# A change to a kernel

A Trainium2 kernel in raw Bass. Each change is traced through the code before it is run; then its result is given, and at the end why.

## The inputs

From the reference program:

~~~python
D_MODEL = 1024
BATCH = 1
SEQ = 256
DEPTH = 2
CONV_WIDTH = D_MODEL // 2
CONV_HEAD_DIM = 64
N_CONV_HEADS = CONV_WIDTH // CONV_HEAD_DIM
CONV_K = 3
SSM_WIDTH = D_MODEL - CONV_WIDTH
SSM_GROUP = 16
SSM_GROUPS = SSM_WIDTH // SSM_GROUP
SSM_STATE = 64
MIX_WIDTH = CONV_WIDTH + SSM_WIDTH
IN_COLS = 3 * CONV_WIDTH + SSM_WIDTH
D_FF = ((8 * D_MODEL // 3 + 127) // 128) * 128
PLE_DIM = 256
EPS = 1e-6
DT_MIN = 1e-3
DT_MAX = 1e-1
kernel_name = "hymba_style_conv_s5_macaron_trunk"
~~~

The reference program's inputs, by name, type and shape:

~~~text
x: float32 [1, 256, 1024]
p: float32 [2, 1, 256, 256]
ffn1_norm: float32 [2, 1024]
ffn1_w_gate: float32 [2, 1024, 2816]
ffn1_w_up: float32 [2, 1024, 2816]
ffn1_w_down: float32 [2, 2816, 1024]
mix_norm: float32 [2, 1024]
w_in: float32 [2, 1024, 2048]
conv_w: float32 [2, 3, 512]
conv_b: float32 [2, 512]
ssm_A_re: float32 [2, 32, 64]
ssm_A_im: float32 [2, 32, 64]
ssm_B_re: float32 [2, 32, 64, 16]
ssm_B_im: float32 [2, 32, 64, 16]
ssm_C_re: float32 [2, 32, 16, 64]
ssm_C_im: float32 [2, 32, 16, 64]
ssm_D: float32 [2, 32, 16]
ssm_log_dt: float32 [2, 32]
glu_w: float32 [2, 512, 512]
glu_b: float32 [2, 512]
conv_out_norm: float32 [2, 512]
ssm_out_norm: float32 [2, 512]
w_out: float32 [2, 1024, 1024]
ffn2_norm: float32 [2, 1024]
ffn2_w_gate: float32 [2, 1024, 2816]
ffn2_w_up: float32 [2, 1024, 2816]
ffn2_w_down: float32 [2, 2816, 1024]
ple_norm: float32 [2, 1024]
ple_w_gate: float32 [2, 1024, 1024]
ple_w_proj: float32 [2, 256, 1024]
final_norm: float32 [1024]
~~~

## The kernel

This version passes the check below. Parts that the changes do not touch are left out, as marked.

~~~python
import itertools
import math
from contextlib import ExitStack
import concourse.bass as bass
from concourse import mybir
F32 = mybir.dt.float32
F32R = mybir.dt.float32r
I32 = mybir.dt.int32
ALU = mybir.AluOpType
ACT = mybir.ActivationFunctionType
P = 128
D = 1024
SEQ = 256
DEPTH = 2
NT = SEQ // P
# ... lines 16 to 18 left out
FF = 2816
FC = 256
NFC = FF // FC
PLE = 256
# ... lines 23 to 37 left out
U_PROJ = U_FFN2 + 3 * NFC
# ... lines 39 to 49 left out
TWO_PI_2 = 0.0019350051879882812
TWO_PI_3 = 2 * math.pi - TWO_PI_1 - TWO_PI_2
GELU_C = math.sqrt(2 / math.pi)
GELU_B = math.sqrt(0.044715)
# ... lines 54 to 60 stand in the diff
GLU_BANKS = (6, 7, 1, 0)
Z_BANKS = (1, 0)
# ... lines 63 to 69 stand in the diff
def trunk(nc, x, p, ffn1_norm, ffn1_w_gate, ffn1_w_up, ffn1_w_down, mix_norm, w_in, conv_w, conv_b,
          ssm_A_re, ssm_A_im, ssm_B_re, ssm_B_im, ssm_C_re, ssm_C_im, ssm_D, ssm_log_dt, glu_w, glu_b,
          conv_out_norm, ssm_out_norm, w_out, ffn2_norm, ffn2_w_gate, ffn2_w_up, ffn2_w_down,
          ple_norm, ple_w_gate, ple_w_proj, final_norm, out):
    with ExitStack() as ctx:
        def sb(name, shape, dt=F32):
            return ctx.enter_context(nc.sbuf_tensor(name, shape, dt))
        def sem(name):
            return ctx.enter_context(nc.semaphore(name))
        ps = ctx.enter_context(nc.psum_tensor("ps", [P, 8, 512], F32))
# ... lines 80 to 82 left out
        xres = sb("xres", [P, NT, D])
        uH = sb("uH", [P, KD, SEQ], F32R)
        uL = sb("uL", [P, KD, SEQ], F32R)
        tsq = sb("tsq", [P, 512])
        hTH = sb("hTH", [P, 2, SEQ], F32R)
        hTL = sb("hTL", [P, 2, SEQ], F32R)
        hTf = sb("hTf", [P, 2, SEQ])
        pTH = sb("pTH", [P, 2, SEQ], F32R)
        pTL = sb("pTL", [P, 2, SEQ], F32R)
# ... lines 92 to 95 left out
        pnat = sb("pnat", [P, NT, PLE])
        ident = sb("ident", [P, P])
        ones = sb("ones", [P, P])
        ssq = sb("ssq", [P, NT])
        ssqf = sb("ssqf", [P, 5])
        ms = sb("ms", [P, NT])
        rs = sb("rs", [P, NT])
        ms_y = sb("ms_y", [P, 2, NT])
        rs_y = sb("rs_y", [P, 2, NT])
# ... lines 105 to 110 left out
        sil = bufB[:, 0:512].rearrange("p (t c) -> p t c", t=NT)
        hid = bufB[:, 512:1024].rearrange("p (t c) -> p t c", t=NT)
        hidb = bufB[:, 512:1024].rearrange("p (t k c) -> p t k c", t=NT, k=2)
        hTb = hTf[:].rearrange("p k (t n) -> p t k n", t=NT)
# ... lines 115 to 120 stand in the diff
        dlT = bufA[:, 0:1024]
        sqy = bufA[:, 0:1024].rearrange("p (i n) -> p i n", i=NCH)
        t1 = bufA[:, 0:1024]
        cy = bufA[:, 1024:2048].rearrange("p (i n) -> p i n", i=NCH)
        vv = sb("vv", [P, NCH, SEQ + 2])
        ctmp = sb("ctmp", [P, SEQ])
# ... lines 127 to 132 left out
        dtmp = pnat[:].rearrange("p t d -> p (t d)").rearrange("p (b c) -> p b c", b=NB)
# ... lines 134 to 148 left out
        cnat = regT[:, 0:1024].rearrange("p (r q d c) -> p r q d c", r=2, q=4, d=2)
# ... lines 150 to 158 left out
        u4q = bufB[:, :].rearrange("p (i q c) -> p i q c", i=NCH, q=4)
        yg = lambda h: (ps[:, 6:8, 0:256], ps[:, 2:4, 0:256])[h]
        yq = lambda h: yg(h).rearrange("p g (k q c) -> p g q k c", k=T, q=4)
        by_group = lambda a: a.rearrange("p (g x) -> p g x", g=2)
# ... lines 163 to 169 stand in the diff
        wl_quarter = sem("wl_quarter")
        wh_done, wl_half, wl_done, wt_used = sem("wh_done"), sem("wl_half"), sem("wl_done"), sem("wt_used")
        x_ld = [sem(f"x_ld{t}") for t in range(NT)]
        vec0_ld, vec_ld, bc_ld, fin_ld, stored = (sem(n) for n in ("vec0_ld", "vec_ld", "bc_ld", "fin_ld", "stored"))
        consts = sem("consts")
        pv_full, pvt_ps, pvt_done = sem("pv_full"), sem("pvt_ps"), sem("pvt_done")
        pvt0_ps, pvt0_done = sem("pvt0_ps"), sem("pvt0_done")
        x_ready = sem("x_ready")
        xt_ps, uha_done, uhd_done, ul_done = sem("xt_ps"), sem("uha_done"), sem("uhd_done"), sem("ul_done")
# ... lines 179 to 185 stand in the diff
        kt_ps, kt_done = sem("kt_ps"), sem("kt_done")
        kc_ps, kc_done, kc_full, taps_done = sem("kc_ps"), sem("kc_done"), sem("kc_full"), sem("taps_done")
        rsx_done, ems_done, z_out, u4a_done, u4d_done = (
            sem("rsx_done"), sem("ems_done"), sem("z_out"), sem("u4a_done"), sem("u4d_done"))
        du_ps, dle_done = sem("du_ps"), sem("dle_done")
        diag_done, rsb_ps, rsb_done, us_done = sem("diag_done"), sem("rsb_ps"), sem("rsb_done"), sem("us_done")
        c_out, cv_done = sem("c_out"), sem("cv_done")
        dl_ps, rot_in, scan_done, rot_out, s_done, y_ps = (
            sem("dl_ps"), sem("rot_in"), sem("scan_done"), sem("rot_out"), sem("s_done"), sem("y_ps"))
        convd_done, sq_done, sqs_done, st_ps, msy_done, rsy_done = (
            sem("convd_done"), sem("sq_done"), sem("sqs_done"), sem("st_ps"), sem("msy_done"),
            sem("rsy_done"))
        yh_done, yl_done, xa_done = sem("yh_done"), sem("yl_done"), sem("xa_done")
        ysq_done, cub_done, tanh_done, zg_done = sem("ysq_done"), sem("cub_done"), sem("tanh_done"), sem("zg_done")
        zt_ps, ze_done, zgh_done, zgl_done, s0_done = (
            sem("zt_ps"), sem("ze_done"), sem("zgh_done"), sem("zgl_done"), sem("s0_done"))
        glu_h0, th2_done, yy_done = sem("glu_h0"), sem("th2_done"), sem("yy_done")
        pp_done, gate_done, gx_done = sem("pp_done"), sem("gate_done"), sem("gx_done")
        pool_link, dve_link, fin_done, passed = sem("pool_link"), sem("dve_link"), sem("fin_done"), sem("passed")
        fin_x, fin_part, fin_ms, fin_act, last_half = sem("fin_x"), sem("fin_part"), sem("fin_ms"), sem("fin_act"), sem("last_half")
        PER_SLOT = UNITS // SLOTS
        FFN_BASE = (U_FFN1, U_FFN2)
# ... lines 208 to 224 left out
        def low_at(l, m, q, k):
            nth = (0, 2, 1, 3)[q] if l + m == 0 else q
            return l * 64 + 16 * m + 4 * nth + k + 1
        def by_tensor(l, f, i):
            return l + f == 0 and isinstance(i, int) and i == 0
# ... lines 230 to 234 left out
        def vectors(engine, l, part=slice(None)):
            rows = [(V_NORM[0], ffn1_norm), (V_NORM[1], mix_norm), (V_NORM[2], ffn2_norm), (V_NORM[3], ple_norm),
                    (V_CB, conv_b), (V_GB, glu_b), (V_GA, conv_out_norm), (V_GS, ssm_out_norm)]
            views = [(pvec[row:row + v.shape[1] // P, :], vec(v, l)) for row, v in rows]
            views.append((pvec[V_CW:V_CW + 3 * NCH, :], conv_w[bass.ds(l, 1)].rearrange("o j (k p) -> (o j k) p", p=P)))
            for row, v in ((V_AR, ssm_A_re), (V_AI, ssm_A_im)):
                views.append((pvec[row:row + NB, :], v[bass.ds(l, 1)].rearrange("o (b g) p -> (o b) (g p)", g=2)))
            views.append((ldt[V_LDT:V_LDT + NB, :], ssm_log_dt[bass.ds(l, 1)].rearrange("o (b g) -> (o b) g", g=2)))
            views.append((pvec[V_D:V_D + NB, 96:128], ssm_D[bass.ds(l, 1)].rearrange("o (b g) h -> (o b) (g h)", g=2)))
            for dst, src in views[part]:
                engine.dma_start(dst, src).then_inc(vec_ld, 16)
        def early_load(engine, n, g, k, done, width=1):
            w = (ffn1_w_gate, ffn1_w_up)[g]
            dst = raw[:, n, :].rearrange("p (k g c) -> p k g c", k=4, g=2)[:, k:k + width, g, :]
            src = w[0, n * 4 * P:(n + 1) * 4 * P, 0:FC].rearrange("(k p) c -> p k c", p=P)[:, k:k + width, :]
            engine.dma_start(dst, src).then_inc(done, 16)
        @block.sync
        def _(sp):
            sp.dma_start(xres[:, 0, 0:512], x[0, 0:P, 0:512]).then_inc(x_half_ld, 16)
            for k in range(3):
                early_load(sp, 0, 0, k, quarter_ld[0][k])
# ... lines 256 to 268 stand in the diff
                for dst, src in halves:
                    sp.dma_start(dst, src).then_inc(ld[slot], 16)
            def rows(slot, w2d, row):
                v = w2d[bass.ds(row, 2 * P), :].rearrange("(k p) n -> p k n", p=P)
                return [(raw[:, slot, k * D:(k + 1) * D], v[:, k, :]) for k in range(2)]
            def gate_up(slot, wg, wu, col, part):
                dst = raw[:, slot, :].rearrange("p (k g c) -> p k g c", k=4, g=2)
                return [(dst[:, :, g, :], w[part * 512:(part + 1) * 512, bass.ds(col, FC)].rearrange("(k p) c -> p k c", p=P))
                        for g, w in enumerate((wg, wu))]
            def ffn(l, base, wg, wu, wd, then=None, later=(), middle=None, after=None):
                def chunk(i, parts):
                    for part in parts:
                        slot = (base - 1 + part) % SLOTS
                        unit(l, i * 3 + (base - 1 + part), slot, gate_up(slot, wg, wu, i * FC, part))
                def back(i):
                    slot = (base + 1) % SLOTS
                    unit(l, i * 3 + (base + 1), slot, rows(slot, wd, (i - 1) * FC))
                for part in range(2):
                    slot = (base + part) % SLOTS
                    halves = gate_up(slot, wg, wu, 0, part)
# ... lines 289 to 294 stand in the diff
                if middle:
                    middle()
                back(1)
                if after:
# ... lines 299 to 305 left out
                with sp.Fori(first, NFC) as i:
                    chunk(i, (0, 1))
                    back(i)
                n = base + 3 * NFC - 1
                unit(l, n, n % SLOTS, rows(n % SLOTS, wd, (NFC - 1) * FC))
            def at(w, l):
                return w[bass.ds(l, 1)].rearrange("o a b -> (o a) b")
# ... lines 313 to 322 stand in the diff
            def next_vectors(l):
                sp.wait_ge(pvt_done, l)
                vectors(sp, l)
            for l in range(DEPTH):
# ... lines 327 to 336 left out
                unit(l, U_WOUT_A0, U_WOUT_A0 % SLOTS, rows(U_WOUT_A0 % SLOTS, at(w_out, l), 0))
                unit(l, U_WOUT_A1, U_WOUT_A1 % SLOTS, rows(U_WOUT_A1 % SLOTS, at(w_out, l), 2 * P))
                for j in range(2):
# ... lines 340 to 346 stand in the diff
                    n = U_GATE + j
                    unit(l, n, n % SLOTS, rows(n % SLOTS, at(ple_w_gate, l), j * 2 * P))
            sp.wait_ge(x_ready, DEPTH * 16 + 12)
            sp.dma_start(regT[:, 0:D], final_norm.partition_broadcast(P)).then_inc(fin_ld, 16)
            for t in range(NT):
                if t == 0:
                    sp.wait_ge(fin_act, 1)
                    sp.dma_start(out[0, 0:P, 0:512], pp[:, 0, 0:512]).then_inc(stored, 16)
                sp.wait_ge(fin_done, t + 1)
                sp.dma_start(out[0, t * P:(t + 1) * P, 512:1024], pp[:, t, 512:1024]).then_inc(stored, 16)
            sp.wait_ge(stored, 16 * 4)
        @block.scalar
        def _(act):
            nc.scalar.preload_act_table_set("silu_and_others")
            def split(l, n, slot, load, between=None):
                act.wait_ge(ld[slot], (l * PER_SLOT + load) * 32)
                act.wait_ge(wt_used, l * UNITS + n + 1)
                for a in range(2):
# ... lines 365 to 367 left out
                    nc.scalar.activation(wH[:, slot, w], raw[:, slot, w], ACT.Copy).then_inc(wh_done, 1)
# ... lines 369 to 380 left out
            def last_squares(n):
                t, lo, hi = PIECES[n]
                act.wait_ge(x_ready, DEPTH * 16 + 16 + n + 1)
# ... lines 384 to 387 left out
            def norm_H(l, m, q):
                assert rounded_by(l, m, q) == "act"
                t, h = q // 2, q % 2
                if l + m > 0:
                    act.wait_ge(pvt_done, l + 1)
# ... lines 393 to 405 left out
            def mixer_norm(l):
# ... lines 407 to 410 left out
                for g in range(2):
                    nc.scalar.activation(kcf.rearrange("p (x g c) -> p g x c", g=2, c=GRP)[:, g],
                                         ps[:, g, 0:256].rearrange("p (x c) -> p x c", c=GRP), ACT.Copy).then_inc(kt_done, 1)
# ... lines 414 to 417 left out
                nc.scalar.activation(kcf, ps[:, 0, :], ACT.Copy).then_inc(kc_done, 1)
                E_turned(l, 0, 2)
                def diagonals():
                    for t in range(NT):
                        act.wait_ge(rsx_done, l * 2 + (t + 1))
                        nc.scalar.activation(diag[:, t, :], ident[:], ACT.Copy, scale=rs[:, t:t + 1]).then_inc(diag_done, 1)
                split_at(l, U_IN + 2, diagonals)
                act.wait_ge(rsb_ps, l + 1)
                nc.scalar.activation(rsb[:], ps[:, 4, 0:SEQ], ACT.Copy).then_inc(rsb_done, 1)
                if l not in EI_EARLY:
                    E_turned(l, 1, 0)
            def E_turned(l, r, b):
# ... lines 430 to 432 left out
                nc.scalar.activation((ETr, ETi)[r][:, 4 * b:4 * b + 4, :],
                                     ps[:, E_BANKS[r][b], :].rearrange("p (b c) -> p b c", b=4),
                                     ACT.Copy).then_inc(et_done, 1)
            def silu(l, f, i, unit_b, t):
                if t == 0:
                    act.wait_ge(gu_t0, l * (2 * NFC) + i + (f * NFC + 1))
# ... lines 439 to 447 left out
            def hidden_H(l, f, i):
                src = ps[:, 6, :].rearrange("p (k n) -> p k n", k=2) if by_tensor(l, f, i) else hTf[:]
                act.wait_ge(ht_turned, l * (2 * NFC) + i + (f * NFC + 1))
                if not (isinstance(i, int) and i == 0):
                    act.wait_ge(wt_used, used(l, i * 3 + (FFN_BASE[f] + 1)))
                nc.scalar.activation(hTH[:], src, ACT.Copy).then_inc(hh_done, 1)
            def last_hidden_H(l, f):
                act.wait_ge(ht_turned, l * (2 * NFC) + (f + 1) * NFC)
                for t in range(NT):
                    if t == 0:
                        act.wait_ge(down_t0, l * 2 + (f + 1))
                    else:
                        act.wait_ge(wt_used, used(l, FFN_BASE[f] + 3 * NFC - 2))
                        act.wait_ge(hl_done, l * (2 * NFC + 2) + (f + 1) * (NFC + 1) - 1)
# ... lines 462 to 467 stand in the diff
            def c_turned(l, r):
                act.wait_ge(ct_ps, l * 2 + (r + 1))
                for g in range(2):
                    src = ps[64 * g:64 * g + 64, TURNED[r], :].rearrange("p (b g h) -> p b g h", b=NB, g=2)
# ... lines 472 to 480 stand in the diff
                    def first_silu():
                        act.wait_ge(rs_done, 1)
                        silu(0, 0, 0, 1, 0)
                    split_at(0, 2, first_silu)
                    split_at(0, 3, lambda: silu(0, 0, 0, 1, 1))
                else:
                    act.wait_ge(rs_done, rs_at(l, 2 * f))
                    silus(l, f, 0, base + 1, lambda: split_at(l, base + 3))
                if f == 1 and l + 1 < DEPTH:
                    vectors_turned(l + 1, 0)
                def step(i, split_first=False):
                    if not split_first:
                        hidden_H(l, f, i - 1)
                    for part in range(3):
                        if part == 2:
                            silus(l, f, i, i * 3 + base)
                        u = base + 1 + part
                        inside = split_first and part == 1 and l > 0
                        split(l, i * 3 + u, u % SLOTS, i + (u // SLOTS + 1), (lambda: (c_turned(l, 0), c_turned(l, 1))) if inside else None)
                        if part == 0 and split_first:
                            hidden_H(l, f, i - 1)
# ... lines 502 to 510 stand in the diff
                last_hidden_H(l, f)
            def split_y(l, k, gain):
                src = (cy, zgT)[k]
                if k == 0:
                    act.wait_ge(wt_used, used(l, U_IN + 7))
                for i in range(NCH):
# ... lines 517 to 520 left out
                    nc.scalar.activation(uH[:, y_at(k, i), :], src[:, i, :], ACT.Copy,
# ... lines 522 to 525 left out
            def mixer(l):
                def drive_in(h):
                    act.wait_ge(us_done, l * 2 + (h + 1))
                    for n in range(UA[h]):
                        s, q = n % 4, n // 4
                        nc.scalar.activation(u4q[32 * s:32 * s + 32, 2 * h:2 * h + 2, q, :], zq(h)[32 * q:32 * q + 32, :, :, s],
                                             ACT.Copy).then_inc(u4a_done, 1)
                def drive_evac(h):
# ... lines 534 to 536 left out
                    for n in range(2):
                        nc.scalar.activation(dlT[:, 512 * n:512 * n + 512], ps[:, 2 + 2 * n + h, :], ACT.Copy).then_inc(dle_done, 1)
                def place_taps(k):
                    for s in range(T - k):
                        nc.scalar.activation(taps[32 * s:32 * s + 32, :, 32 * (s + k):32 * (s + k) + 32],
                                             kc[32 * (3 - k):32 * (3 - k) + 32], ACT.Copy).then_inc(taps_done, 1)
# ... lines 543 to 554 left out
                def gelu_evac(h):
                    act.wait_ge(zt_ps, l * 2 + (h + 1))
                    nc.scalar.activation(zgq[:, h], ps[:, 4 + h, :].rearrange("p (k e c) -> p k e c", k=T, e=2),
                                         ACT.Copy, scale=0.5).then_inc(ze_done, 1)
                def gelu_H(h):
# ... lines 560 to 563 left out
                    nc.scalar.activation(dst, zgT[:, 2 * h:2 * h + 2, :], ACT.Copy).then_inc(zgh_done, 1)
# ... lines 565 to 571 left out
                act.wait_ge(kc_full, l + 1)
# ... lines 573 to 579 left out
                act.wait_ge(pvt_done, l + 1)
                nc.scalar.activation(hgb[:], pvT[:, l, V_GB:V_GB + NCH], ACT.Copy, scale=0.5).then_inc(hgb_done, 1)
# ... lines 582 to 611 left out
            def embedding(l):
                for q in range(4):
                    act.wait_ge(wt_used, used(l, U_PROJ))
                    nc.scalar.activation(pp[:, q // 2, (q % 2) * 512:(q % 2) * 512 + 512],
                                         ps[:, SIDE_BANKS[q], :], ACT.Copy, scale=0.5).then_inc(pp_done, 1)
# ... lines 617 to 661 left out
            def first_norm():
# ... lines 663 to 673 left out
                nc.scalar.activation(pvT[:, 0, 0:KD], ps[:, 7, 0:KD], ACT.Copy).then_inc(pvt0_done, 1)
                act.wait_ge(pvt0_done, 1)
                act.wait_ge(wt_used, 2)
                def weights(n, k):
                    if k < len(quarter_ld[n]):
                        act.wait_ge(quarter_ld[n][k], 32)
                    else:
                        act.wait_ge(ld[n], 32)
                    w = slice(512 * k, 512 * k + 512)
                    nc.scalar.activation(wH[:, n, w], raw[:, n, w], ACT.Copy).then_inc(wh_done, 1)
# ... lines 684 to 704 left out
            def finish(t):
                act.wait_ge(rs_done, 3 * DEPTH + (t + 1))
                act.wait_ge(fin_x, t + 1)
                nc.scalar.activation(pp[:, t, 0:512], pp[:, t, 0:512], ACT.Copy, scale=rs[:, t:t + 1]).then_inc(fin_act, 1)
# ... lines 709 to 712 left out
            for l in range(DEPTH):
# ... lines 714 to 718 left out
                norm(l, 3, U_GATE, U_GATE + 1)
                embedding(l)
        @block.vector
        def _(dve):
# ... lines 723 to 729 stand in the diff
                ins.then_inc(dve_link, 1)
                dve.wait_ge(dve_link, links[0])
            def half_split(l, n, slot, a):
                w = slice(a * UNIT // 2, (a + 1) * UNIT // 2)
                dve.wait_ge(wh_done, l * (2 * UNITS) + n * 2 + (a + 5))
                nc.vector.tensor_tensor(wL[:, slot, w], raw[:, slot, w], wH[:, slot, w].bitcast(F32),
                                        ALU.subtract).then_inc((wl_half, wl_done)[a], 1)
# ... lines 737 to 741 left out
            def high_part(l, m, q):
                t, h = q // 2, q % 2
                if rounded_by(l, m, q) == "dve":
                    if l + m == 0:
                        dve.wait_ge(xt_ps, (None, 3, None, 4)[q])
                    else:
                        dve.wait_ge(pvt_done, l + 1)
# ... lines 749 to 756 left out
            def low_part(l, m, q, k):
# ... lines 758 to 760 left out
                nc.vector.scalar_tensor_tensor(uL[at], ps[:, 2 + q, k * P:(k + 1) * P], pvT[:, l, g:g + 1],
                                               uH[at].bitcast(F32), ALU.mult, ALU.subtract).then_inc(ul_done, 1)
# ... lines 763 to 798 left out
            def hidden(l, f, i, between=None):
                for t in range(NT):
                    if t == 1 and between:
                        between()
                    dve.wait_ge(sil_done, l * (4 * NFC) + i * 2 + (f * 2 * NFC + t + 1))
                    nc.vector.scalar_tensor_tensor(hid[:, t, :], ps[:, t, FC:2 * FC], rs[:, t:t + 1], sil[:, t, :],
                                                   ALU.mult, ALU.mult).then_inc(hid_done, 1)
            def hidden_L(l, f, i):
                dve.wait_ge(hh_done, l * (2 * NFC + 2) + i + (f * (NFC + 1) + 1))
                src = ps[:, 6, :].rearrange("p (k n) -> p k n", k=2) if by_tensor(l, f, i) else hTf[:]
                nc.vector.tensor_tensor(hTL[:], src, hTH[:].bitcast(F32), ALU.subtract).then_inc(hl_done, 1)
# ... lines 810 to 815 left out
            def turn_blocks(l, f, i):
                dve.wait_ge(hid_done, l * (4 * NFC) + i * 2 + (f * 2 * NFC + 2))
# ... lines 818 to 822 left out
            def ffn(l, f):
                base = FFN_BASE[f]
                def between():
                    if f == 0:
                        split_at(l, base + 2)
                    split_at(l, base + 3)
                if l + f == 0:
                    half_split(0, 2, 2, 0)
                    hidden(0, 0, 0, lambda: half_split(0, 2, 2, 1))
                    split_at(0, 3)
                else:
# ... lines 834 to 844 stand in the diff
                    for part in range(3):
                        u = base + 1 + part
                        if part == 2:
                            hidden(l, f, i)
                            if split_first:
                                split(l, i * 3 + u, u % SLOTS)
                            if turned:
                                turn_blocks(l, f, i)
                        if part == 0 and split_first:
# ... lines 854 to 865 stand in the diff
                        turn_Ei(l, s)
                step(NFC - 1, turned=False)
                for t in range(NT):
                    dve.wait_ge(hh_done, l * (2 * NFC + 2) + (f * (NFC + 1) + NFC + t))
# ... lines 870 to 875 stand in the diff
                dve.wait_ge(wt_used, used(l, U_IN + h))
                dve.wait_ge(rsb_done, l * 2 + 1)
                z = ps[:, Z_BANKS[h], :].rearrange("p (i n) -> p i n", i=2)
# ... lines 879 to 890 left out
            def v_evac(l, h):
                dve.wait_ge(wt_used, used(l, U_IN + 3 + 2 * h))
                dve.wait_ge(c_out, l * 2 + (h + 1))
                i = slice(2 * h, 2 * h + 2)
# ... lines 895 to 905 left out
            def rotate_in(l, h):
# ... lines 907 to 916 left out
                nc.vector.tensor_tensor(zi, zi, zb, ALU.subtract).then_inc(rot_in, 1)
# ... lines 918 to 923 left out
            def rotate_out(l, h):
# ... lines 925 to 932 left out
                nc.vector.tensor_tensor(sr, sr, va, ALU.subtract).then_inc(s_done, 1)
                dve.wait_ge(rot_out, l * 8 + (4 * h + 4))
                nc.vector.tensor_tensor(si_, si_, vb, ALU.add).then_inc(s_done, 1)
            def rest_y(l, k, gain):
                src = (cy, zgT)[k]
                for i in range(NCH):
                    dve.wait_ge(yh_done, l * 8 + (4 * k + i + 1))
                    nc.vector.scalar_tensor_tensor(uL[:, y_at(k, i), :], src[:, i, :], pvT[:, l, gain + i:gain + i + 1],
                                                   uH[:, y_at(k, i), :].bitcast(F32), ALU.mult, ALU.subtract).then_inc(yl_done, 1)
# ... lines 942 to 949 left out
            def conv(l, i):
# ... lines 951 to 954 left out
                nc.vector.scalar_tensor_tensor(o, vv[:, i, 0:SEQ], cw(0), o, ALU.mult, ALU.add).then_inc(convd_done, 1)
            def mixer(l):
# ... lines 957 to 968 left out
                def gelu_L(h):
# ... lines 970 to 972 left out
                    nc.vector.tensor_tensor(low, zgT[:, 2 * h:2 * h + 2, :], high.bitcast(F32),
                                            ALU.subtract).then_inc(zgl_done, 1)
# ... lines 975 to 1084 left out
            def weighted(t):
                if t == 0:
                    dve.wait_ge(fin_ld, 16)
                dve.wait_ge(x_ready, DEPTH * 16 + 16 + 2 * t + 1)
                nc.vector.tensor_tensor(pp[:, t, 0:512], xres[:, t, 0:512], regT[:, 0:512], ALU.mult).then_inc(fin_x, 1)
            def last_mean():
                dve.wait_ge(fin_part, 1)
                dve.wait_ge(ssq_done, 8 * DEPTH + 5)
                nc.vector.tensor_tensor(ms[:, 1:2], ms[:, 1:2], ssqf[:, 4:5], ALU.add).then_inc(fin_ms, 1)
            def finish(t):
                dve.wait_ge(rs_done, 3 * DEPTH + (t + 1))
                nc.vector.scalar_tensor_tensor(pp[:, t, 512:1024], xres[:, t, 512:1024], rs[:, t:t + 1], regT[:, 512:1024],
                                               ALU.mult, ALU.mult).then_inc(fin_done, 1)
            def first_norm():
                def low(t, k):
                    dve.wait_ge(first_uh, (k + 1, 5 + (k | 1))[t])
                    at = (slice(None), k, slice(t * P, (t + 1) * P))
                    nc.vector.scalar_tensor_tensor(uL[at], first_turned(t, k), pvT[:, 0, k:k + 1], uH[at].bitcast(F32),
                                                   ALU.mult, ALU.subtract).then_inc(ul_done, 1)
                def weights(n, k):
                    w = slice(512 * k, 512 * k + 512)
                    dve.wait_ge(wh_done, 4 * n + k + 1)
                    nc.vector.tensor_tensor(wL[:, n, w], raw[:, n, w], wH[:, n, w].bitcast(F32),
                                            ALU.subtract).then_inc((wl_quarter, wl_half, wl_quarter, wl_done)[k], 1)
# ... lines 1109 to 1142 left out
        def _(pool):
            g = nc.gpsimd
            g.memset(pvec[:], 0.0).then_inc(consts, 1)
            g.memset(ident[:], 0.0).then_inc(consts, 1)
            pool.wait_ge(consts, 2)
            g.affine_select(out=ident[:], in_=ident[:], compare_op=ALU.not_equal, fill=1.0, base=0,
                            pattern=[[-1, P]], channel_multiplier=1).then_inc(consts, 1)
            g.memset(mhalf[:], -0.5).then_inc(consts, 1)
# ... lines 1151 to 1154 left out
            g.memset(mone[:], -1.0).then_inc(consts, 1)
            for t in range(NCH):
                last = g.memset(vv[:, t, 0:2], 0.0)
            last.then_inc(consts, 1)
            pool.wait_ge(consts, 6)
            links = [0]
            def inv_rms(l, m):
                four = 4.0 if m == 3 else 1.0
                pool.wait_ge(ssq_done, l * 8 + (2 * m + 2))
                pool.sem_inc(passed, 1)
                link(g.tensor_scalar(ms[:], ssq[:], four / D, four * EPS, ALU.mult, ALU.add))
                g.tensor_tensor(rs[:], ms[:], mhalf[:, 0:NT], ALU.pow).then_inc(rs_done, 1)
# ... lines 1167 to 1203 left out
            def spread_steps(l):
                pool.wait_ge(pool_link, links[0])
                pool.wait_ge(vec_ld, (l + 1) * (16 * NPV) - 16)
                g.tensor_copy(pvec[V_LDT:V_LDT + NB, :].rearrange("b (g p) -> b g p", g=2),
                              ldt[V_LDT:V_LDT + NB, :].unsqueeze(2).to_broadcast([NB, 2, ST])).then_inc(pv_full, 1)
            def setup_E(l):
                pool.wait_ge(pvt_done, l + 1)
# ... lines 1211 to 1307 left out
            def setup_G0(l):
                pool.wait_ge(ct_done, l * 4 + 4)
# ... lines 1310 to 1313 left out
            def setup_G(l):
                for k in range(1, T + 1):
                    n_r, n_i = powers[k]
# ... lines 1317 to 1323 stand in the diff
                for t in range(NT):
                    pool.wait_ge(ssq_done, l * 8 + (t + 3))
                    link(g.tensor_scalar(ms[:, t:t + 1], ssq[:, t:t + 1], 1.0 / D, EPS, ALU.mult, ALU.add))
# ... lines 1327 to 1332 left out
                g.tensor_tensor(kc[96:128], kc[96:128], dtmp[96:128], ALU.add).then_inc(kc_full, 1)
                pool.wait_ge(kc_full, l + 1)
# ... lines 1335 to 1337 left out
                for k in range(2):
# ... lines 1339 to 1342 left out
                    g.tensor_tensor(rs_y[:, k, :], ms_y[:, k, :], mhalf[:, 0:NT], ALU.pow).then_inc(rsy_done, 1)
            clear_tables(regE, Gr, Gi)
            for t in range(NT):
                pool.wait_ge((x_half_ld, x1_half_ld)[t], 16)
                pool.wait_ge(x_ld[t], 16)
                pool.sem_inc(x_ready, (18, 2)[t])
# ... lines 1349 to 1368 left out
            pool.wait_ge(ssq_done, 8 * DEPTH + 1)
            link(g.tensor_scalar(ms[:, 0:1], ssqf[:, 0:1], 1.0, EPS, ALU.mult, ALU.add))
            pool.wait_ge(ssq_done, 8 * DEPTH + 2)
            link(g.tensor_tensor(ms[:, 0:1], ms[:, 0:1], ssqf[:, 1:2], ALU.add))
            g.tensor_tensor(rs[:, 0:1], ms[:, 0:1], mhalf[:, 0:1], ALU.pow).then_inc(rs_done, 1)
            pool.wait_ge(ssq_done, 8 * DEPTH + 3)
            link(g.tensor_scalar(ms[:, 1:2], ssqf[:, 2:3], 1.0, EPS, ALU.mult, ALU.add))
            pool.wait_ge(ssq_done, 8 * DEPTH + 4)
# ... lines 1377 to 1380 left out
        def _(pe):
            mul = nc.tensor.matmul
            pe.sem_inc(wt_used, SLOTS)
            pe.sem_inc(xt_ps, 2)
# ... lines 1385 to 1416 left out
            def turn_vectors(l):
                pe.wait_ge(pv_full, l + 1)
                nc.tensor.transpose(ps[:, 7, 0:P], pvec[:], ident[:]).then_inc(pvt_ps, 1)
            def first_gate_up(l, f):
                base = FFN_BASE[f]
                last_quarter = {1: lambda: turn_x(l, 0, 3)} if f == 0 else {}
                for t in range(NT):
                    for part in range(2):
                        def ready(k, t=t, part=part):
                            pe.wait_ge(ul_done, low_at(l, 2 * f, 2 * t + part, k))
# ... lines 1427 to 1430 left out
                        if t == 0:
                            pe.wait_ge(wl_half, l * UNITS + (base + part + 1))
# ... lines 1433 to 1437 left out
            def very_first_gate_up():
                def tile(n, t, k):
# ... lines 1440 to 1443 left out
                    else:
                        pe.wait_ge(ul_done, low_at(0, 0, 2 * t + 1, k))
                    pe.wait_ge(wh_done, 4 * n + k + 1)
                    mul(ps[:, t, :], uH[at], wH[:, n, w], start=n == 0 and k == 0, stop=False)
                    pe.wait_ge(ul_done, low_at(0, 0, 2 * t + n, k))
# ... lines 1449 to 1498 left out
            def down(l, f, i, n, slot, first=False, **more):
                pe.wait_ge(hl_done, l * (2 * NFC + 2) + i + (f * (NFC + 1) + 1))
# ... lines 1501 to 1506 left out
            def turn_hidden(l, f, i):
                pe.wait_ge(hid_done, l * (4 * NFC) + i * 2 + (f * 2 * NFC + 2))
                for k in range(2):
                    for t in range(NT):
                        last = nc.tensor.transpose(ps[:, 6, k * SEQ + t * P:k * SEQ + (t + 1) * P],
                                                   hid[:, t, k * P:(k + 1) * P], ident[:])
                last.then_inc(ht_turned, 1)
            def hidden_read(l, f, i):
                pe.wait_ge(hid_done, l * (4 * NFC) + i * 2 + (f * 2 * NFC + 2))
            def step(l, f, i):
                base = FFN_BASE[f]
                hidden_read(l, f, i - 1)
                for part in range(2):
                    gate_up(l, i * 3 + (base - 1 + part), (base - 1 + part) % SLOTS, part)
                down(l, f, i - 1, i * 3 + (base + 1), (base + 1) % SLOTS)
            def tap_round(l, r):
                for n, (gains, tables) in enumerate(((Gr, Er), (Gi, Ei))):
                    for j in range(4):
                        b = 4 * r + j
                        for g in range(2):
                            rows = slice(ST * g, ST * g + ST)
# ... lines 1528 to 1531 left out
            def turn_taps(l):
                pe.wait_ge(kt_done, 2 * l + 2)
                for r in range(4):
# ... lines 1535 to 1555 stand in the diff
                    very_first_gate_up()
                else:
                    first_gate_up(l, f)
                if l + f == 0:
                    pe.wait_ge(wl_half, 3)
                else:
                    take(l, base + 2)
                for t in range(NT):
                    pe.wait_ge(hid_done, l * (4 * NFC) + (f * 2 * NFC + t + 1))
                    gate_up_tile((base + 2) % SLOTS, 0, t, {2: lambda: take(0, 2)} if l + f + t == 0 else {})
# ... lines 1566 to 1581 stand in the diff
                i = NFC - 1
                hidden_read(l, f, i - 1)
                for part in range(2):
                    n = base + 3 * i - 1 + part
                    gate_up(l, n, n % SLOTS, part)
                n = base + 3 * i + 1
                down(l, f, i - 1, n, n % SLOTS, say_t0=down_t0, between=lambda: turn_hidden(l, f, i))
                last_down(l, f)
            def w_in_unit(l, j, beside={}):
# ... lines 1591 to 1603 left out
                for i in range(2):
                    for k in range(KD):
                        if (i, k) in beside:
                            beside[i, k]()
                        if j == 0 and i == 0:
                            pe.wait_ge(ul_done, low_at(l, 1, 2 + k // 4, k % 4))
# ... lines 1610 to 1613 left out
            def turn_E(l, r, b):
# ... lines 1615 to 1618 left out
                elif r == 1:
                    pe.wait_ge(ul_done, low_at(l, 1, 3, 3))
                elif b >= 2:
                    pe.wait_ge(ul_done, low_at(l, 1, b - 2, 3))
# ... lines 1623 to 1626 left out
            def spread_scale(l):
                pe.wait_ge(ul_done, low_at(l, 1, 3, 3))
# ... lines 1629 to 1637 left out
            def mixer(l):
# ... lines 1639 to 1660 left out
                def outputs(h):
# ... lines 1662 to 1671 left out
                    for q in range(4):
                        for n, (states, gains) in enumerate(((Sr, Gr), (Si, Gi))):
                            for e in range(2):
                                for g in range(2):
                                    b, rows = 4 * (2 * h + e) + q, slice(ST * g, ST * g + ST)
                                    last = mul(yq(h)[64 * e:64 * e + 64, g, q], states[rows, b, :],
                                               gains[rows, b, 1:T + 1, GRP * g:GRP * g + GRP], start=False, stop=q == 3 and n == 1)
                    last.then_inc(y_ps, 1)
                def turn_y(h):
                    pe.wait_ge(zg_done, l * 2 + (h + 1))
                    for k in range(T):
# ... lines 1683 to 1689 stand in the diff
                turn_x(l, 1, 3)
                for b in range(4):
                    turn_E(l, 0, b)
                turn_taps(l)
# ... lines 1694 to 1713 left out
                for h in range(2):
                    pe.wait_ge(zgl_done, l * 2 + (h + 1))
                    for i in range(NCH):
                        if h == 0 and i >= 2:
                            pe.wait_ge(z_out, l * 4 + (i + 1))
                        for k in range(2 * h, 2 * h + 2):
                            c = slice(i * P, (i + 1) * P)
                            high, low = (hTH[:, k, :], hTL[:, k, :]) if h == 0 else (uH[:, NCH + k, :], uL[:, NCH + k, :])
                            last = mm3(ps[:, GLU_BANKS[i], 0:SEQ], w[:, k, c], r[:, k, c], high, low, k == 0, k == NCH - 1)
# ... lines 1723 to 1735 left out
                stats(l, 1)
                pe.wait_ge(yl_done, l * 8 + 8)
                rows2(l, U_WOUT_S + 1, uH, uL, y_at(1, 2), SIDE_BANKS, False, True, say_t0=acc_t0,
                      beside=[turn_tile0(l, 2)])
# ... lines 1740 to 1745 stand in the diff
                rows2(l, U_GATE, uH, uL, 0, ACC, True, False, between=lambda: pe.wait_ge(ul_done, low_at(l, 3, 3, 3)))
                rows2(l, U_GATE + 1, uH, uL, 2, ACC, False, False)
                pe.wait_ge(pp_done, l * 4 + 4)
                turned = {4: lambda: turn_x(l + 1, 0, 0), 5: lambda: turn_x(l + 1, 0, 1)} if l + 1 < DEPTH else {}
                if l + 1 == DEPTH:
# ... lines 1751 to 1754 left out
                    for h in range(2):
                        for j in (2, 3):
                            for k in range(2):
                                at = (slice(None), 2 * j + k, slice(P, 2 * P))
                                slot, w = (U_GATE + j) % SLOTS, slice(D * k + 512 * h, D * k + 512 * h + 512)
# ... lines 1760 to 1778 left out
            def first_turn(t):
                pe.wait_ge((x_half_ld, x1_half_ld)[t], 16)
                for k in range(4):
                    x_k = xres[:, t, k * P:(k + 1) * P]
                    if t == 0:
                        mul(first_turned(t, k), x_k, ident[:], start=True, stop=True).then_inc(first_xt, 1)
                    else:
                        nc.tensor.transpose(first_turned(t, k), x_k, ident[:]).then_inc(first_xt, 1)
            pe.wait_ge(ones_done, 1)
            warm(6)
            pe.wait_ge(consts, 3)
            pe.wait_ge(vec0_ld, 16)
            nc.tensor.transpose(ps[:, 7, 0:KD], pvec0[0:KD, :], ident[0:KD, 0:KD]).then_inc(pvt0_ps, 1)
# ... lines 1792 to 1817 left out
~~~

## The check

Each version is built for the chip and then run in the instruction-level simulator with its race detector on. The run must end, and the outputs must be finite and agree with the reference within bounds. A version can fail by a data race, a semaphore race, a deadlock, NaN or inf, wrong values, a read of memory that it has not written, or a refusal by the build. The simulator fills memory that was never written with NaN and refuses most reads of bytes that still belong to an earlier tile.

## Change 1, to the kernel above

~~~diff
--- before.py
+++ after.py
@@ -54,7 +54,7 @@
 UA = (8, 16)
 DVE_LINKS = 4
 NPV = 13
-NBC = 5
+NBC = 4
 NB_B = 2
 ACC = (2, 3, 4, 5)
 SIDE_BANKS = (0, 1, 6, 7)
@@ -63,7 +63,7 @@
 E_BANKS = ((6, 7, 2, 3), (6, 7, 3, 5))
 EA = (0, 2)
 STAT = (256, 0)
-TURNED = (2, 3, 7)
+TURNED = (2, 3)
 EI_EARLY = (1,)
 EI_CHUNKS = (6, 7, 8, 9)
 PIECES = ((0, 0, 512), (0, 512, 1024), (1, 0, 512), (1, 512, 768), (1, 768, 1024))
@@ -115,6 +115,7 @@
         u4 = bufB[:, :].rearrange("p (b c) -> p b c", b=NB)
         bufA = sb("bufA", [P, 2048])
         pp = bufA[:, :].rearrange("p (t n) -> p t n", t=NT)
+        pT = bufA[:, 0:512].rearrange("p (k n) -> p k n", k=2)
         zq = lambda h: ps[:, Z_BANKS[h], :].rearrange("p (i c s) -> p i c s", i=2, s=T)
         diag = bufA[:, 1024:1280].rearrange("p (t n) -> p t n", t=NT)
         rsb2 = tsq[:, 0:SEQ]
@@ -163,7 +164,7 @@
         zgq = zgT.rearrange("p (h e) (c k) -> p h k e c", h=2, k=T)
         thv = th.rearrange("p (i n) -> p i n", i=NCH)
         ld = [sem(f"ld{s}") for s in range(SLOTS)]
-        quarter_ld = [sem(f"unit0_quarter{k}_ld") for k in range(3)], [sem(f"unit1_quarter{k}_ld") for k in range(2)]
+        quarter_ld = [sem(f"unit0_quarter{k}_ld") for k in range(3)], [sem("unit1_half_ld")] * 2
         x_half_ld, x1_half_ld, b_ld = sem("x_half_ld"), sem("x1_half_ld"), sem("b_ld")
         cleared = sem("cleared")
         ones_done, first_xt, first_uh = sem("ones_done"), sem("first_xt"), sem("first_uh")
@@ -179,7 +180,7 @@
         ssq_done, rs_done = sem("ssq_done"), sem("rs_done")
         gu_t0, sil_done, hid_done, down_t0 = sem("gu_t0"), sem("sil_done"), sem("hid_done"), sem("down_t0")
         ht_turned, hh_done, hl_done, acc_t0 = sem("ht_turned"), sem("hh_done"), sem("hl_done"), sem("acc_t0")
-        ct_ps, ct_done, pt_ps, pth_done = sem("ct_ps"), sem("ct_done"), sem("pt_ps"), sem("pth_done")
+        ct_ps, ct_done, p_ld, pt_done, pth_done = sem("ct_ps"), sem("ct_done"), sem("p_ld"), sem("pt_done"), sem("pth_done")
         ptl_done, hgb_done = sem("ptl_done"), sem("hgb_done")
         ssm_ready, et_ps, et_done = sem("ssm_ready"), sem("et_ps"), sem("et_done")
         etd_done, eti_done = sem("etd_done"), sem("eti_done")
@@ -256,13 +257,9 @@
             early_load(sp, 0, 0, 3, ld[0])
             for t in range(NT):
                 sp.dma_start(xres[:, t, 512:1024], x[0, t * P:(t + 1) * P, 512:1024]).then_inc(x_ld[t], 16)
-            for k in range(2):
+            for k in (0, 2):
                 for g in range(2):
-                    early_load(sp, 1, g, k, quarter_ld[1][k])
-            for g in range(2):
-                early_load(sp, 1, g, 2, ld[1], 2)
-            sp.wait_ge(consts, 1)
-            vectors(sp, 0, slice(1, NPV))
+                    early_load(sp, 1, g, k, (quarter_ld[1] + [ld[1]])[k], 2)
             def unit(l, n, slot, halves):
                 sp.wait_ge(wl_done, l * UNITS + n + 1)
                 sp.sem_inc(passed, 1)
@@ -289,6 +286,9 @@
                     if l > 0 or base > 0:
                         unit(l, base + part, slot, halves)
                 chunk(1, (0,))
+                if l + base == 0:
+                    sp.wait_ge(consts, 1)
+                    vectors(sp, 0, slice(1, NPV))
                 if then:
                     then()
                 chunk(1, (1,))
@@ -313,10 +313,12 @@
             def couplings_C(l):
                 sp.wait_ge(x_ready, l * 16 + 12)
                 sp.sem_inc(passed, 1)
-                sp.dma_start(pnat[:], p[bass.ds(l, 1), 0].rearrange("o (t p) d -> p (o t) d", p=P)).then_inc(bc_ld, 16)
                 for r, c in enumerate((ssm_C_re, ssm_C_im)):
                     for d in range(2):
                         sp.dma_start(cnat[:, r, :, d, :], c[bass.ds(l, 1)].rearrange("o (q g) h p -> (g h) (o q) p", g=8)).then_inc(bc_ld, 16)
+            def embedding_input(l):
+                sp.wait_ge(kc_full, l + 1)
+                sp.dma_start(pnat[:], p[bass.ds(l, 1), 0].rearrange("o (t p) d -> p (o t) d", p=P)).then_inc(p_ld, 16)
             def couplings_B(l):
                 for dst, b in ((br, ssm_B_re), (bi, ssm_B_im)):
                     sp.dma_start(dst, b[bass.ds(l, 1)].rearrange("o (b g) p h -> (g p) (o b) h", g=2)).then_inc(b_ld, 16)
@@ -340,7 +342,7 @@
                     n = U_WOUT_S + j
                     unit(l, n, n % SLOTS, rows(n % SLOTS, at(w_out, l), CW + j * 2 * P))
                 ffn(l, U_FFN2, at(ffn2_w_gate, l), at(ffn2_w_up, l), at(ffn2_w_down, l),
-                    (lambda: next_vectors(l + 1)) if l + 1 < DEPTH else None,
+                    lambda: (embedding_input(l), next_vectors(l + 1) if l + 1 < DEPTH else None),
                     (lambda: couplings_C(l + 1), lambda: couplings_B(l + 1)) if l + 1 < DEPTH else ())
                 unit(l, U_PROJ, U_PROJ % SLOTS, rows(U_PROJ % SLOTS, at(ple_w_proj, l), 0))
                 for j in range(4):
@@ -462,6 +464,8 @@
                     nc.scalar.activation(hTH[:, :, t * P:(t + 1) * P],
                                          ps[:, 6, :].rearrange("p (k n) -> p k n", k=2)[:, :, t * P:(t + 1) * P],
                                          ACT.Copy).then_inc(hh_done, 1)
+                if f == 1:
+                    p_turned(l)
             def vectors_turned(l, first):
                 act.wait_ge(pvt_ps, l + 1)
                 nc.scalar.activation(pvT[:, l, first:P], ps[:, 7, first:P], ACT.Copy).then_inc(pvt_done, 1)
@@ -472,9 +476,8 @@
                     nc.scalar.activation((cr, nci)[r][64 * g:64 * g + 64], src[:, :, g, :], ACT.Copy,
                                          scale=(1.0, -1.0)[r]).then_inc(ct_done, 1)
             def p_turned(l):
-                act.wait_ge(pt_ps, l + 1)
-                nc.scalar.activation(pTH[:], ps[:, TURNED[2], :].rearrange("p (k n) -> p k n", k=2),
-                                     ACT.Copy).then_inc(pth_done, 1)
+                act.wait_ge(pt_done, l + 1)
+                nc.scalar.activation(pTH[:], pT, ACT.Copy).then_inc(pth_done, 1)
             def ffn(l, f):
                 base = FFN_BASE[f]
                 if l + f == 0:
@@ -502,9 +505,6 @@
                             if l == 0:
                                 c_turned(l, 0)
                                 c_turned(l, 1)
-                                p_turned(l)
-                        if inside:
-                            p_turned(l)
                 step(1, split_first=f == 0)
                 with act.Fori(2, NFC) as i:
                     step(i)
@@ -723,7 +723,6 @@
             nc.vector.memset(ones[:], 1.0).then_inc(ones_done, 1)
             nc.vector.memset(taps[:], 0.0).then_inc(cleared, 1)
             dve.sem_inc(wl_done, SLOTS)
-            dve.sem_inc(ptl_done, 1)
             links = [0]
             def link(l, ins):
                 links[0] += 1
@@ -834,11 +833,18 @@
                     hidden(l, f, 0, between)
                 if not by_tensor(l, f, 0):
                     turn_blocks(l, f, 0)
-                def params_L():
+                def turn_p(a):
+                    dve.wait_ge(p_ld, (l + 1) * 16)
+                    for b in range(4):
+                        last = nc.vector.transpose(
+                            pT.rearrange("p k (t n) -> p t k n", t=NT)[32 * b:32 * b + 32, :, :, 32 * a:32 * a + 32],
+                            pnat[:].rearrange("p t (k c) -> p t k c", k=2)[32 * a:32 * a + 32, :, :, 32 * b:32 * b + 32])
+                    if a == 3:
+                        last.then_inc(pt_done, 1)
+                def p_L():
                     dve.wait_ge(pth_done, l + 1)
-                    nc.vector.tensor_tensor(pTL[:], ps[:, TURNED[2], :].rearrange("p (k n) -> p k n", k=2),
-                                            pTH[:].bitcast(F32), ALU.subtract).then_inc(ptl_done, 1)
-                def step(i, turned=True, params=False, split_first=False):
+                    nc.vector.tensor_tensor(pTL[:], pT, pTH[:].bitcast(F32), ALU.subtract).then_inc(ptl_done, 1)
+                def step(i, turned=True, split_first=False):
                     if split_first:
                         half_split(l, i * 3 + base + 1, (base + 1) % SLOTS, 0)
                     hidden_L(l, f, i - 1)
@@ -854,12 +860,16 @@
                             half_split(l, i * 3 + u, u % SLOTS, 1)
                         elif part < 2 or not split_first:
                             split(l, i * 3 + u, u % SLOTS)
-                        if part == min(l, 1) and params:
-                            params_L()
-                step(1, params=f == 0, split_first=f == 0)
+                step(1, split_first=f == 0)
                 early = f == 0 and l in EI_EARLY
-                with dve.Fori(2, EI_CHUNKS[0] if early else NFC - 1) as i:
+                with dve.Fori(2, EI_CHUNKS[0] if early else NFC - 1 if f == 0 else NFC - 3) as i:
                     step(i)
+                if f == 1:
+                    step(NFC - 3)
+                    turn_p(0)
+                    step(NFC - 2)
+                    turn_p(1)
+                    turn_p(2)
                 if early:
                     for s, i in enumerate(EI_CHUNKS):
                         step(i)
@@ -870,6 +880,8 @@
                     nc.vector.tensor_tensor(hTL[:, :, t * P:(t + 1) * P],
                                             ps[:, 6, :].rearrange("p (k n) -> p k n", k=2)[:, :, t * P:(t + 1) * P],
                                             hTH[:, :, t * P:(t + 1) * P].bitcast(F32), ALU.subtract).then_inc(hl_done, 1)
+                    if f == 1:
+                        (lambda: turn_p(3), p_L)[t]()
             def two(ap):
                 return ap.unsqueeze(1).to_broadcast([P, 2, SEQ])
             def scaled_u(l, h):
@@ -1317,7 +1329,8 @@
                     cmul(halves(Gr, k), halves(Gi, k), cr, nci, over_h(n_r), over_h(n_i), pah, pbh, ALU.add, ALU.subtract)
                 g.engine_nop().then_inc(ssm_ready, 1)
             def feedthrough(l):
-                pool.wait_ge(pt_ps, l + 1)
+                if l > 0:
+                    pool.wait_ge(pt_done, l)
                 link(g.tensor_tensor(dtmp[96:128], ident[96:128, 96:128].unsqueeze(1).to_broadcast([32, NB, 32]),
                                      pvT[96:128, l, V_D:V_D + NB].unsqueeze(2).to_broadcast([32, NB, 32]), ALU.mult))
             def mixer(l):
@@ -1535,21 +1548,14 @@
                     last = nc.tensor.transpose(ps[:, 0, P * r:P * r + P], kcf[:, P * r:P * r + P], ident[:])
                 last.then_inc(kc_ps, 1)
             def turn_params(l, which):
-                if which < 2:
-                    if which == 0:
-                        pe.wait_ge(pvt_done, l + 1)
-                        pe.wait_ge(bc_ld, (l + 1) * (16 * NBC))
-                        pe.wait_ge(ul_done, low_at(l, 0, 3, 3))
-                    for q in range(4):
-                        last = nc.tensor.transpose(ps[:, TURNED[which], q * P:(q + 1) * P],
-                                                   cnat[:, which, q, :, :].rearrange("p d c -> p (d c)"), ident[:])
-                    last.then_inc(ct_ps, 1)
-                else:
-                    for k in range(2):
-                        for t in range(NT):
-                            last = nc.tensor.transpose(ps[:, TURNED[which], k * SEQ + t * P:k * SEQ + (t + 1) * P],
-                                                       pnat[:, t, k * P:(k + 1) * P], ident[:])
-                    last.then_inc(pt_ps, 1)
+                if which == 0:
+                    pe.wait_ge(pvt_done, l + 1)
+                    pe.wait_ge(bc_ld, (l + 1) * (16 * NBC))
+                    pe.wait_ge(ul_done, low_at(l, 0, 3, 3))
+                for q in range(4):
+                    last = nc.tensor.transpose(ps[:, TURNED[which], q * P:(q + 1) * P],
+                                               cnat[:, which, q, :, :].rearrange("p d c -> p (d c)"), ident[:])
+                last.then_inc(ct_ps, 1)
             def ffn(l, f):
                 base = FFN_BASE[f]
                 if l + f == 0:
@@ -1566,16 +1572,16 @@
                     if f == 1 and t == 1 and l + 1 < DEPTH:
                         turn_vectors(l + 1)
                 hidden_read(l, f, 0)
-                if by_tensor(l, f, 0):
-                    turn_hidden(l, f, 0)
                 take(l, base + 3)
                 gate_up_tile((base + 3) % SLOTS, 1, 0)
                 if f == 0:
-                    for which in range(3):
+                    for which in range(2):
                         turn_params(l, which)
                 gate_up_tile((base + 3) % SLOTS, 1, 1)
                 if f == 0:
                     pe.wait_ge(ct_done, l * 4 + 4)
+                if by_tensor(l, f, 0):
+                    turn_hidden(l, f, 0)
                 down(l, f, 0, base + 4, (base + 4) % SLOTS, first=True)
                 with pe.Fori(2, NFC - 1) as i:
                     step(l, f, i)
@@ -1683,7 +1689,6 @@
                         last = nc.tensor.transpose(ps[:, 4 + h, P * k:P * k + P], t1[:, 512 * h + P * k:512 * h + P * k + P], ident[:])
                     last.then_inc(zt_ps, 1)
                 pe.wait_ge(ssm_ready, l * 2 + 1)
-                pe.wait_ge(ptl_done, l + 2)
                 for r in range(4):
                     tap_round(l, r)
                 turn_x(l, 1, 2)
@@ -1740,6 +1745,7 @@
             def embedding(l):
                 if l + 1 < DEPTH:
                     pe.wait_ge(pvt_done, l + 2)
+                pe.wait_ge(ptl_done, l + 1)
                 rows2(l, U_PROJ, pTH, pTL, 0, SIDE_BANKS, True, True,
                       between=lambda: (turn_x(l, 3, 2), turn_x(l, 3, 3)))
                 pe.wait_ge(ul_done, low_at(l, 3, 1, 3))
~~~

### Trace

1. The hunks, in order.
- NBC goes from 5 to 4 (`bc_ld` count), and TURNED loses bank 7.
- `pT` is a new view of bufA[:, 0:512].
- `quarter_ld[1]` becomes one semaphore listed twice; `pt_ps` goes, and `p_ld` and `pt_done` appear.
- The SP prologue loads unit 1 in halves, and `vectors(sp, 0, ...)` moves into `ffn` after `chunk(1, (0,))`.
- The `pnat` load leaves `couplings_C` for `embedding_input`, issued in FFN2.
- ACT: `p_turned` now waits on `pt_done`, reads `pT`, and runs after `last_hidden_H` when f == 1. Its calls in `step` go.
- DVE: the `ptl_done` seed goes, `params_L` becomes `turn_p`/`p_L`, and the FFN2 loop is split.
- Pool: `feedthrough` waits on `pt_done` instead of `pt_ps`.
- PE: `turn_params` loses its third part, `turn_hidden(0,0,0)` moves below the `ct_done` wait, the mixer's `ptl_done` wait goes, and one is added in `embedding`.

2. Unit 1 loads. k = 0 selects `unit1_half_ld` and k = 2 selects `ld[1]`, each for g = 0, 1 with width 2. Each semaphore receives 2 × 16 = 32. `weights(1, k)` waits for 32 on the half semaphore for k = 0, 1, and on `ld[1]` for k = 2, 3. The wait is for the sum of both DMAs, so it is met only when both have fully landed, as the Trainium skill's page on DMA requires. This closes.

3. Vectors. slice(1, 13) issues 12 DMAs, 192 counts. `spread_steps(0)` waits for 13·16 − 16 = 192, and for l = 1 the total is 192 + 208 = 400 = 26·16 − 16. The `consts` wait moves along with the loads. SP passes it once Pool's first memset is done, so no load starves there.

4. `bc_ld`: two tensors times two halves d give 4 DMAs per layer, and PE waits for (l + 1)·64. The counts agree.

5. `pnat`. `embedding_input(l)` waits for `kc_full` ≥ l + 1, which is incremented by the `g.tensor_tensor(kc[96:128], ..., dtmp[96:128], ...)` that reads `dtmp`, a view of the same bytes. For l = 1 `feedthrough` waits for `pt_done` ≥ 1 before writing `dtmp`, so DVE's reads for layer 0 precede it, and through `kc_full` ≥ 2 they precede the next DMA. In the other direction `p_ld` ≥ (l + 1)·16 guards `turn_p`. Ordered both ways. Pool's position of `feedthrough` against its own `pvt_done` wait is left out.

6. `turn_p` blocks. For a = 1, b = 2 the input is pnat partitions 32–63, columns 64–95 of each k; the output is pT partitions 64–95, token columns 32–63 of each t. Both have shape [32, 2, 2, 32]. A DVE transpose works on 32×32 blocks, so pT[64 + j, k, 128t + 32 + i] takes pnat[32 + i, t, 128k + 64 + j], as needed. There is one SBUF input, so none of these transposes can be the two-input instruction that the hang rule starts from. Every a from 0 to 3 occurs once: 0 after `step(NFC - 3)`, 1 and 2 after `step(NFC - 2)`, 3 in the last loop.

7. Tail of FFN2: can ACT and DVE wait on each other? ACT does hh for t = 0, then t = 1 after DVE's hl of t = 0, then `p_turned`. DVE does hl t = 0, `turn_p(3)` raising `pt_done`, then hl t = 1, then `p_L` waiting for `pth_done`. Each wait looks backwards, so no cycle. `ptl_done` then reaches l + 1, the value PE's `embedding` waits for; the removed seed of 1 matches the change from l + 2.

8. `pT` shares bytes with `pp[:, 0, 0:512]`. `embedding` on ACT writes `pp` after `wt_used` for U_PROJ, whose matmuls follow `ptl_done`, so both readers of `pT` are finished. Any other users of bufA during FFN2 would lie in left-out lines and are not judged.

9. The mixer's removed `ptl_done` wait guarded the DVE read of bank 7 by `params_L`. That read has gone, and nothing printed reads the old third TURNED bank.

10. The moved `turn_hidden` (l = f = 0). PE now runs `gate_up_tile(..., 1, 0)`, `turn_params` 0 and 1, `gate_up_tile(..., 1, 1)`, then `pe.wait_ge(ct_done, l * 4 + 4)`, so 4, and only afterwards `turn_hidden(0, 0, 0)`, which raises `ht_turned` to 1. Does ACT supply `ct_done` without needing `ht_turned`?

11. `ct_done` is raised inside `c_turned`, once per g, so 4 needs both calls. Printed calls are in `ffn` on ACT. The `inside` route requires `l > 0`, so it is closed for l = 0. The other route is in `step(1, split_first=True)`: at part 0 the line `if part == 0 and split_first:` is followed by `hidden_H(l, f, i - 1)`, and immediately after it, in the same block, come `if l == 0:`, `c_turned(l, 0)`, `c_turned(l, 1)`. The hunk numbering places `if l == 0:` at 502, directly below `hidden_H`.

12. `hidden_H(0, 0, 0)` begins with `act.wait_ge(ht_turned, 0 + 0 + (0 + 1))`, so 1. Can another increment supply that 1? DVE skips `turn_blocks(0, 0, 0)` because `by_tensor(0, 0, 0)` is true. Its next `turn_blocks`, for i = 1, comes in part 2 of `step(1)`, after `hidden_L(0, 0, 0)`, which waits for `hh_done` ≥ 1; that is raised by the Copy at the end of the same blocked `hidden_H`. So no.

13. The ring is therefore PE waiting for `ct_done` ≥ 4, ACT holding `c_turned` behind `hidden_H`, and `hidden_H` waiting for `ht_turned` from PE's next instruction block. Before the change `turn_hidden` preceded `turn_params`, so `ht_turned` was 1 before the `ct_done` wait. Could a seed break the ring? `setup_G0` waits for `l * 4 + 4`, exactly four per layer, which leaves no room for a seed on `ct_done`. A seed on `ht_turned` would equally have let `hidden_H` read bank 6 too early.

14. Weighing. Loads, counts, the block transposes and the buffer reuse of `pnat` and `pT` close on printed lines. The three-way wait in layer 0, FFN1, chunk 1 depends on no timing and comes before any of the new transposes run. Forecast: PE, ACT and then DVE stop for ever, and the run does not end.

Verdict before the run: it deadlocks (chance of passing: 4 in 100).

### Result

The version deadlocked.

~~~text
DeadlockException: Deadlock detected!
simulate(): machine quiescent with 34 timeline(s) still parked — deadlock:
  core 0 I-124: parked on SemWait { wait: SyncWait { sync_type: semaphore, id: 117, ant_name: Some("wl_done"), wait_mode: sem_ge_reg, wait_value: None, wait_reg: Some("SP_tmp_121") }, receive_overhead_ns: 0 }
  core 0 I-1616: parked on SemWait { wait: SyncWait { sync_type: semaphore, id: 144, ant_name: Some("hh_done"), wait_mode: sem_ge_imm, wait_value: Some(1), wait_reg: None }, receive_overhead_ns: 7 }
  core 0 I-3747: parked on SemWait { wait: SyncWait { sync_type: semaphore, id: 148, ant_name: Some("ct_done"), wait_mode: sem_ge_imm, wait_value: Some(4), wait_reg: None }, receive_overhead_ns: 35 }
[cut]
~~~

## Trying a fix

Steps 10 to 13 found it. The message's `ct_done` wait for 4 is PE's, ahead of `turn_hidden`; its `hh_done` wait for 1 is DVE's `hidden_L`, behind ACT's `hidden_H`. Moving `turn_hidden` set it off. The repair tried here raises `ht_turned` before that wait; the old place does.

~~~diff
--- before.py
+++ after.py
@@ -1573,4 +1573,6 @@
                         turn_vectors(l + 1)
                 hidden_read(l, f, 0)
+                if by_tensor(l, f, 0):
+                    turn_hidden(l, f, 0)
                 take(l, base + 3)
                 gate_up_tile((base + 3) % SLOTS, 1, 0)
@@ -1581,6 +1583,4 @@
                 if f == 0:
                     pe.wait_ge(ct_done, l * 4 + 4)
-                if by_tensor(l, f, 0):
-                    turn_hidden(l, f, 0)
                 down(l, f, 0, base + 4, (base + 4) % SLOTS, first=True)
                 with pe.Fori(2, NFC - 1) as i:
~~~

`turn_hidden` again needs only `hid_done`, so `hidden_H` runs, both `c_turned` calls follow, and `ct_done` reaches 4 before `down` writes banks 2 and 3. Bank 6 is used in the order that passed before. What remains is whatever the deadlock hid: the new `pT` bytes in bufA during FFN2, and the `pnat` reuse. The printed waits cover these, but the left-out lines keep some risk for bufA. Chance of passing: 85 in 100.

The patched version passed the check.

The pass confirms that the ring is gone in the simulator and that no fault hidden by it fails the check; the patched version was not run on a chip. The patch cures the fault. It gives up only the change's later place for `turn_hidden(0, 0, 0)`. Directly above the `ct_done` wait, after the second gate tile, would also break this ring. No hunk is proven alone.

The try says that the message's `ct_done` wait for 4 is PE's. The message's `ct_done` line names no engine, and Pool's `setup_G0(0)` waits for the same count. That PE stands at its wait follows from the code, not from that line of the message.

## Why change 1 failed

A wait blocks its engine's later instructions, so an increment must not stand below a wait whose supplier needs it. The rule comes from the code. Before the change `turn_hidden` stood above the `ct_done` wait.

The cycle is independent of timing. A chip would hang too; the Trainium skill's page on debugging hangs lists an unsatisfiable set of waits as a cause. No chip run is shown.

The trace in hindsight. The forecast was right, and steps 10 to 13 decided it.

Step 7 holds: ACT's t = 1 waits for `hl_done` at (f + 1)(NFC + 1) − 1 within the layer, which is the count DVE raises at its own t = 0, so the tail waits form no cycle.

Step 9 is too wide in its last clause: `vectors_turned` still reads bank 7 through `ps[:, 7, first:P]`. What is gone is every printed use of `TURNED[2]`.

Steps 5 and 8 rested partly on left-out lines and said so. The patched version's pass settles, for the simulator, the doubts on `pnat` and `pT`.

To carry over. When a change moves an instruction that raises a semaphore below a wait on the same engine, follow that wait to its supplier on the other engine and check whether the supplier stands behind the moved increment.
